# Reordering of the per-head normalisation of the retention output across the tensor, vector and scalar engines

A Trainium2 kernel in raw Bass, reviewed for correctness before it was run.

## The reference

~~~python
import math
import jax, jax.numpy as jnp
from jax import lax
import numpy as np
D_MODEL = 1024
BATCH = 1
SEQ = 256
DEPTH = 2
N_A = DEPTH // 2
N_B = DEPTH - N_A
D_FF = ((8 * D_MODEL // 3) + 255) // 256 * 256
RET_DK = 256
RET_HEADS = D_MODEL // RET_DK
RET_DV = 2 * D_MODEL // RET_HEADS
RET_CHUNK = 128
RET_ROT_BASE = 10000.0
ATT_HD = 64
ATT_QH = D_MODEL // ATT_HD
ATT_KVH = ATT_QH // 8
ATT_G = ATT_QH // ATT_KVH
WINDOW = 128
ROPE_THETA = 10000.0
NORM_EPS = 1e-6
NEG_INF = -1e30
kernel_name = "yoco_retention_swa_sink_macaron"
def rms_norm(x, g):
    xf = x.astype(jnp.float32)
    y = xf * lax.rsqrt(jnp.mean(xf * xf, axis=-1, keepdims=True) + NORM_EPS)
    return (y * g.astype(jnp.float32)).astype(x.dtype)
def swiglu(h, w_in, w_out):
    gate, up = jnp.split(h @ w_in, 2, axis=-1)
    return (jax.nn.silu(gate) * up) @ w_out
def rope_half(x):
    s, d = x.shape[1], x.shape[-1]
    inv_freq = 1.0 / (ROPE_THETA ** (jnp.arange(0, d, 2, dtype=jnp.float32) / d))
    ang = jnp.arange(s, dtype=jnp.float32)[:, None] * inv_freq[None, :]
    cos, sin = jnp.cos(ang)[None, :, None, :], jnp.sin(ang)[None, :, None, :]
    xf = x.astype(jnp.float32)
    x1, x2 = xf[..., : d // 2], xf[..., d // 2:]
    return jnp.concatenate([x1 * cos - x2 * sin, x2 * cos + x1 * sin], axis=-1).astype(x.dtype)
def retnet_rotate(x):
    b, s, h, d = x.shape
    freq = 1.0 / (RET_ROT_BASE ** jnp.linspace(0.0, 1.0, d // 2, dtype=jnp.float32))
    ang = jnp.arange(s, dtype=jnp.float32)[:, None] * freq[None, :]
    cos, sin = jnp.cos(ang)[None, :, None, :], jnp.sin(ang)[None, :, None, :]
    xp = x.reshape(b, s, h, d // 2, 2)
    xe, xo = xp[..., 0], xp[..., 1]
    return jnp.stack([xe * cos - xo * sin, xo * cos + xe * sin], axis=-1).reshape(b, s, h, d)
def retention(h, w_in, w_out):
    b, s, _ = h.shape
    nc = s // RET_CHUNK
    dq = RET_HEADS * RET_DK
    dv = RET_HEADS * RET_DV
    q, k, v, g = jnp.split(h @ w_in, [dq, 2 * dq, 2 * dq + dv], axis=-1)
    q = retnet_rotate(q.astype(jnp.float32).reshape(b, s, RET_HEADS, RET_DK))
    k = retnet_rotate(k.astype(jnp.float32).reshape(b, s, RET_HEADS, RET_DK)) * (RET_DK ** -0.5)
    v = v.astype(jnp.float32).reshape(b, s, RET_HEADS, RET_DV)
    log_gamma = jnp.log(1.0 - 2.0 ** (-5.0 - jnp.arange(RET_HEADS, dtype=jnp.float32)))
    n = jnp.arange(RET_CHUNK, dtype=jnp.float32)
    diff = n[:, None] - n[None, :]
    decay_mask = jnp.where(diff[None] >= 0,
                           jnp.exp(jnp.maximum(diff, 0.0)[None] * log_gamma[:, None, None]), 0.0)
    xi = jnp.exp((n[:, None] + 1.0) * log_gamma[None, :])[:, :, None]
    zeta = jnp.exp((RET_CHUNK - 1.0 - n[:, None]) * log_gamma[None, :])[:, :, None]
    chunk_decay = jnp.exp(RET_CHUNK * log_gamma)[:, None, None]
    def to_chunks(t):
        return jnp.moveaxis(t.reshape(b, nc, RET_CHUNK, RET_HEADS, t.shape[-1]), 1, 0)
    def step(state, qkv):
        qc, kc, vc = qkv
        scores = jnp.einsum('bchd,bmhd->bhcm', qc, kc) * decay_mask
        inner = jnp.einsum('bhcm,bmhe->bche', scores, vc)
        cross = jnp.einsum('bchd,bhde->bche', qc, state) * xi
        state = state * chunk_decay + jnp.einsum('bmhd,bmhe->bhde', kc * zeta, vc)
        return state, inner + cross
    state0 = jnp.zeros((b, RET_HEADS, RET_DK, RET_DV), jnp.float32)
    _, out = lax.scan(step, state0, (to_chunks(q), to_chunks(k), to_chunks(v)))
    out = jnp.moveaxis(out, 0, 1).reshape(b, s, RET_HEADS, RET_DV)
    out = out * lax.rsqrt(jnp.mean(out * out, axis=-1, keepdims=True) + NORM_EPS)
    out = out.reshape(b, s, dv).astype(h.dtype) * jax.nn.silu(g)
    return out @ w_out
def shared_kv(x, kv_norm, kv_w, k_norm):
    b, s, _ = x.shape
    k, v = jnp.split(rms_norm(x, kv_norm) @ kv_w, 2, axis=-1)
    k = rope_half(rms_norm(k.reshape(b, s, ATT_KVH, ATT_HD), k_norm))
    v = v.reshape(b, s, ATT_KVH, ATT_HD)
    return k, v
def window_attention(h, k, v, w_q, q_norm, sinks, w_o):
    b, s, _ = h.shape
    nb = s // WINDOW
    q = rope_half(rms_norm((h @ w_q).reshape(b, s, ATT_QH, ATT_HD), q_norm))
    qb = jnp.moveaxis(q.reshape(b, nb, WINDOW, ATT_KVH, ATT_G, ATT_HD), 1, 0)
    def band(t):
        prev = jnp.pad(t, ((0, 0), (WINDOW, 0), (0, 0), (0, 0)))[:, :s]
        cur = t.reshape(b, nb, WINDOW, ATT_KVH, ATT_HD)
        prev = prev.reshape(b, nb, WINDOW, ATT_KVH, ATT_HD)
        return jnp.moveaxis(jnp.concatenate([prev, cur], axis=2), 1, 0)
    kb, vb = band(k), band(v)
    qi = jnp.arange(WINDOW)[:, None]
    kj = jnp.arange(2 * WINDOW)[None, :]
    rel = qi + WINDOW - kj
    sink_logits = jnp.broadcast_to(
        sinks.astype(jnp.float32).reshape(ATT_KVH, ATT_G)[None, :, :, None, None],
        (b, ATT_KVH, ATT_G, WINDOW, 1))
    scale = ATT_HD ** -0.5
    def block(args):
        qx, kx, vx, blk = args
        sc = jnp.einsum('bqkgd,bjkd->bkgqj', qx.astype(jnp.float32), kx.astype(jnp.float32)) * scale
        valid = (rel >= 0) & (rel < WINDOW) & (blk * WINDOW + kj - WINDOW >= 0)
        sc = jnp.where(valid[None, None, None], sc, NEG_INF)
        p = jax.nn.softmax(jnp.concatenate([sc, sink_logits], axis=-1), axis=-1)[..., :-1]
        return jnp.einsum('bkgqj,bjkd->bqkgd', p.astype(vx.dtype), vx)
    o = lax.map(block, (qb, kb, vb, jnp.arange(nb)))
    o = jnp.moveaxis(o, 0, 1).reshape(b, s, ATT_QH * ATT_HD)
    return o @ w_o
def setup_inputs(seed: int = 0) -> dict:
    key = jax.random.key(seed)
    ks = jax.random.split(key, 20)
    f32 = jnp.float32
    def w(k, shape, fan_in):
        return jax.random.normal(k, shape, f32) * (fan_in ** -0.5)
    def gain(k, shape):
        return 1.0 + 0.02 * jax.random.normal(k, shape, f32)
    return {
        "x": jax.random.normal(ks[0], (BATCH, SEQ, D_MODEL), f32),
        "ffn1_norm": gain(ks[1], (DEPTH, D_MODEL)),
        "ffn1_w_in": w(ks[2], (DEPTH, D_MODEL, 2 * D_FF), D_MODEL),
        "ffn1_w_out": w(ks[3], (DEPTH, D_FF, D_MODEL), D_FF),
        "mix_norm": gain(ks[4], (DEPTH, D_MODEL)),
        "ffn2_norm": gain(ks[5], (DEPTH, D_MODEL)),
        "ffn2_w_in": w(ks[6], (DEPTH, D_MODEL, 2 * D_FF), D_MODEL),
        "ffn2_w_out": w(ks[7], (DEPTH, D_FF, D_MODEL), D_FF),
        "ret_w_in": w(ks[8], (N_A, D_MODEL, 2 * RET_HEADS * RET_DK + 2 * RET_HEADS * RET_DV), D_MODEL),
        "ret_w_out": w(ks[9], (N_A, RET_HEADS * RET_DV, D_MODEL), RET_HEADS * RET_DV),
        "kv_norm": gain(ks[10], (D_MODEL,)),
        "kv_w": w(ks[11], (D_MODEL, 2 * ATT_KVH * ATT_HD), D_MODEL),
        "k_norm": gain(ks[12], (ATT_HD,)),
        "attn_w_q": w(ks[13], (N_B, D_MODEL, ATT_QH * ATT_HD), D_MODEL),
        "q_norm": gain(ks[14], (N_B, ATT_HD)),
        "attn_sinks": 0.1 * jax.random.normal(ks[15], (N_B, ATT_QH), f32),
        "attn_w_o": w(ks[16], (N_B, ATT_QH * ATT_HD, D_MODEL), ATT_QH * ATT_HD),
    }
def reference(x, ffn1_norm, ffn1_w_in, ffn1_w_out, mix_norm, ffn2_norm, ffn2_w_in, ffn2_w_out,
              ret_w_in, ret_w_out, kv_norm, kv_w, k_norm, attn_w_q, q_norm, attn_sinks, attn_w_o):
    k_sh, v_sh = None, None
    for i in range(DEPTH):
        x = x + 0.5 * swiglu(rms_norm(x, ffn1_norm[i]), ffn1_w_in[i], ffn1_w_out[i])
        hm = rms_norm(x, mix_norm[i])
        if i < N_A:
            x = x + retention(hm, ret_w_in[i], ret_w_out[i])
        else:
            j = i - N_A
            x = x + window_attention(hm, k_sh, v_sh, attn_w_q[j], q_norm[j], attn_sinks[j], attn_w_o[j])
        x = x + 0.5 * swiglu(rms_norm(x, ffn2_norm[i]), ffn2_w_in[i], ffn2_w_out[i])
        if i == N_A - 1:
            k_sh, v_sh = shared_kv(x, kv_norm, kv_w, k_norm)
    return x
_drawn_inputs = setup_inputs
def setup_inputs(seed=0):
    import zlib
    import numpy as np
    out = dict(_drawn_inputs(seed))
    spreads = {}
    factors = {'ffn1_norm': 3.987,
     'ffn2_norm': 5.566,
     'kv_norm': 8.0,
     'k_norm': 8.0,
     'q_norm': 8.0,
     'attn_sinks': 8.0}
    for name, (base, spread) in spreads.items():
        noise = np.random.default_rng([zlib.crc32(name.encode()), seed]).standard_normal(out[name].shape)
        drawn = base * np.exp(spread * noise) if base else spread * noise
        out[name] = __import__('jax').numpy.asarray(drawn.astype(out[name].dtype))
    for name, factor in factors.items():
        out[name] = (out[name] * factor).astype(out[name].dtype)
    return out
~~~

## The kernel before

This version passed the check below.

Parts that the change does not touch are left out, as marked.

~~~python
import numpy as np
import concourse.bass as bass
from concourse import mybir
F32 = mybir.dt.float32
F32R = mybir.dt.float32r
I32 = mybir.dt.int32
ALU = mybir.AluOpType
ACT = mybir.ActivationFunctionType
AX = mybir.AxisListType
ds = bass.ds
P = 128
T = 256
D = 1024
DT = D // P
F = ((8 * D // 3) + 255) // 256 * 256
FT = F // P
GROUPS = FT // 2
EPS = 1e-6
SQRT_SCALE = 9.0 / 64.0
V_SCALE = (64.0 / 9.0) ** 2
HEADS_R, DK, DV = 4, 256, 512
YT = HEADS_R * DV // P
HEADS_Q, HD, KVH = 16, 64, 2
CH = 8
NEG = -1e30
TWO_0A, TWO_0B, OWN_0, OWN_1, TWO_1A, TWO_1B = range(6)
SOFTMAXES = [(0, 1, 0, 4), (0, 1, 4, 4), (0, 0, 0, CH), (1, 0, 0, CH), (1, 1, 0, 4), (1, 1, 4, 4)]
SCALED_BY_ACT = (TWO_0A, TWO_0B)
K_BANK = 6
Q_T_BANKS = ((1, 3), (2, 3))
SCORE_BANKS = ((4, 5), (6, 7), (4, 5), (4, 5), (6, 7), (1, 2))
P_T_BANKS = ((0, 1), (6, 7), (0, 1), (7, 0), (2, 1), (1, 2))
VALUE_BANKS = (0, 0, 7, 0)
WO_BANKS = (3, 4, 5, 6)
WARM_UP = 9
SLOTS = 4
UNIT = 2048
OUT_UNIT = FT // 2 * P
PHASES = [("in", 0, 22), ("out", 0, 16), ("ret", 0, 24), ("ret_out", 0, 8), ("in", 1, 22), ("out", 1, 16),
# ... lines 40 to 44 left out
UNITS = _n
# ... lines 46 to 50 left out
NORMS = 6
KV_GAIN = 6
FFN_NORM = (0, 2, 3, 5)
RET, ATT = 1, 4
LATE_NORMS = (0, 5)
HEAD_SUMS = HEADS_R
CREDIT = 2
# ... lines 58 to 74 left out
def trunk(nc, x_t, gains, w_in, w_out, w_ret, w_ret_out, w_kv, w_q, w_o, rot, decay, rope, head_gains,
# ... lines 76 to 141 left out
    ps = nc.alloc_psum_tensor("ps", [P, 8, 512], F32)
    SUM, FIRST_SUM = 7, 3
# ... lines 144 to 198 left out
    with nc.Block() as block:
# ... lines 200 to 244 left out
        def _(act):
# ... lines 246 to 277 left out
                nc.scalar.activation(tmp[:, g % 2, 0:512], tmp[:, g % 2, 0:512], ACT.Silu).then_inc(in_silu, 1)
            def first_groups(f):
                u, c = FIRST["in", f], GROUPS * f
                lo_halves(u, 0, c + 1)
                split(u + 4)
                split(u + 5)
                lo_halves(u + 2, 1, c + 2)
                split(u + 6)
                silu_gate(0, c + 1)
                silu_gate(1, c + 2)
                split(u + 7)
            def out_evac(n, d, done, units, scale, i=0, per=0, bank=None):
                c = DT * n + d + 1 + per * i
                bank = 4 + d % 2 if bank is None else bank
                early = units[:1] if n == RET and d == 0 else ()
                for u in early:
                    split(u)
                act.wait_ge(used, done + 4 * i)
                act.wait_ge(x_done, c)
                nc.scalar.activation(tmp[:, d % 2, 0:T], ps[:, bank, T:2 * T], ACT.Copy,
                                     scale=scale).then_inc(out_lo_half, 1)
                first = units[len(early):1] if d < DT - 2 else ()
                for u in first:
                    split(u, i)
                if n + 1 < NORMS:
                    h_hi_tile(n + 1, d, i, per)
                for u in units[len(early) + len(first):]:
                    split(u, i)
            def ffn(f):
                m, u = FFN_NORM[f], FIRST["in", f]
                late = f in (0, 3)
                if late:
                    first_groups(f)
                    in_evac(f, 2)
                else:
                    in_evac(f, 0)
                with act.Fori(1 if late else 0, 4) as i:
                    in_evac(f, 1, i)
                    in_evac(f, 2, i)
                if f == 2:
                    act.wait_ge(mask_loaded, 48)
                    nc.scalar.activation(mask_r[:], mask[:], ACT.Copy)
                    nc.scalar.activation(ident_r[:], ident[:], ACT.Copy).then_inc(masks_ready, 1)
                    for d in range(DT):
                        nc.scalar.activation(h_kv[:, d, 0:T], x[:, d, :], ACT.Copy,
                                             scale=gain[:, KV_GAIN * DT + d:KV_GAIN * DT + d + 1]).then_inc(kvh_hi, 1)
                in_evac(f, 9)
                in_evac(f, 10)
                if f == 2:
                    act.wait_ge(used, FIRST["kv", 0] + 1)
                    act.wait_ge(r_ready, 1)
                    for t in range(2):
                        nc.scalar.activation(kv_nat[:, t, :], ps[:, 6 + t, 0:KVH * HD], ACT.Copy,
                                             scale=r_col[:, 2 * t:2 * t + 1]).then_inc(kv_copied, 1)
                    for t in range(2):
                        nc.scalar.activation(v_sb[:, :, t, :],
                                             ps[:, 6 + t, KVH * HD:2 * KVH * HD].rearrange("p (g e) -> p g e", g=KVH),
                                             ACT.Copy, scale=r_col[:, 2 * t:2 * t + 1]).then_inc(v_ready, 1)
                    split(FIRST["kv", 0] + 4)
                u = FIRST["out", f]
                with act.Fori(0, 3) as i:
                    out_evac(m, 0, u + 2, (u + 4, u + 5), 0.5, i, 2)
                    out_evac(m, 1, u + 4, (u + 6, u + 7), 0.5, i, 2)
                out_evac(m, 6, u + 14, (u + 16, u + 17), 0.5)
                if f < 3:
                    out_evac(m, 7, u + 16, (u + 18, u + 19), 0.5)
            def ret_head(c):
                u = FIRST["ret", 0] + 6 * c
                def lo_half(j):
                    act.wait_ge(used, u + (1, 2, 5, 6)[j])
                    b = (0, 2, 2, 0)[j]
                    if j >= 2:
                        act.wait_ge(rot_ready, 2 * c + j - 1)
                    t = tmp[:, j % 2, 0:512].rearrange("p (a n) -> p a n", a=2)
                    nc.scalar.activation(t, ps[:, b:b + 2, T:2 * T], ACT.Copy).then_inc(pair_lo_half, 1)
                def silu(j):
                    act.wait_ge(g_scaled, 2 * c + j - 1)
                    act.wait_ge(y_done, c + 1)
                    t = tmp[:, j % 2, 0:512].rearrange("p (a n) -> p a n", a=2)
                    nc.scalar.activation(gate[:, 2 * (j - 2):2 * (j - 2) + 2, :], t, ACT.Silu).then_inc(g_silu, 1)
                lo_half(0)
                split(u + 4)
                lo_half(1)
                split(u + 5)
                if c:
                    store_y(c - 1)
                split(u + 6)
                act.wait_ge(used, u + 4)
                nc.scalar.activation(v_nat[:], ps[:, 0:2, :], ACT.Copy).then_inc(v_copied, 1)
                split(u + 7)
                lo_half(2)
                split(u + 8)
                silu(2)
                lo_half(3)
                split(u + 9)
                silu(3)
                act.wait_ge(pv_done, c + 1)
                act.wait_ge(sum_added, added_for(RET) + c)
                nc.scalar.activation(y_sq[:].rearrange("p (b a) n -> p b (a n)", b=2), ps[:, 5:7, :],
                                     ACT.Square).then_inc(y_squared, 1)
            def store_y(c):
                act.wait_ge(y_done, c + 2)
                nc.scalar.activation(y_t[:, 4 * c:4 * c + 4, 0:T], y_f[:], ACT.Copy).then_inc(y_hi, 1)
            def keys_to_rows():
                act.wait_ge(kt_done, 1)
                nc.scalar.activation(k_t[:].rearrange("p g (t n) -> p t g n", t=2),
                                     ps[:, K_BANK, :].rearrange("p (t g n) -> p t g n", t=2, g=KVH),
                                     ACT.Copy).then_inc(kt_ready, 1)
            def squares(c, t):
                act.wait_ge(q_done[1] if (c, t) == (1, 0) else roped[c][t], 1)
                nc.scalar.activation(q_sq[c][:, t, :], ps[:, 2 * c + t, :], ACT.Square).then_inc(q_squared[c][t], 1)
            def heads_to_rows(c, t):
                act.wait_ge(qt_done[c][t], 1)
                nc.scalar.activation(q_t[c][:, :, t * P:(t + 1) * P],
                                     ps[:, Q_T_BANKS[c][t], :].rearrange("p (a n) -> p a n", a=4),
                                     ACT.Copy).then_inc(qt_ready[c][t], 1)
            def exps(e):
                c, b, h0, n = SOFTMAXES[e]
                s = (s_two if b else s_own)[c]
                act.wait_ge(max_ready, e + 1)
                for j in range(h0, h0 + n):
                    nc.scalar.activation(s[:, j, :], scores(e, j), ACT.Exp, bias=sm[:, e, 1, j:j + 1],
                                         scale=hs[2 + c][:, CH * b + j:CH * b + j + 1],
                                         accum_out=sm[:, e, 3, j:j + 1])
                nc.scalar.activation(sm[:, e, 2, h0:h0 + n], sm[:, e, 2, h0:h0 + n], ACT.Exp).then_inc(exp_done, 1)
            def scaled_p(e):
                c, b, h0, n = SOFTMAXES[e]
                s = (s_two if b else s_own)[c]
                act.wait_ge(sums_ready, e + 1)
                for j in range(h0, h0 + n):
                    ins = nc.scalar.activation(s[:, j, :], s[:, j, :], ACT.Copy, scale=sm[:, e, 4, j:j + 1])
                ins.then_inc(p_scaled, 1)
            def rows_of_p(e, r):
                c, b, h0, n = SOFTMAXES[e]
                pt = pt_two if b else pt_own
                heads = 4 // (1 + b)
                first = h0 + heads * r
                if c:
                    act.wait_ge(o_done[first // 4], 2)
                act.wait_ge(pt_done[e][r], 1)
                nc.scalar.activation(pt[:, first:first + heads, :, :],
                                     ps[:, P_T_BANKS[e][r], :].rearrange("p (a k n) -> p a k n", a=heads, n=P),
                                     ACT.Copy).then_inc(pt_ready[e][r], 1)
            def output_hi(k):
                act.wait_ge(o_done[k], 2)
                nc.scalar.activation(o_t[:, 2 * k:2 * k + 2, 0:T],
                                     ps[:, VALUE_BANKS[k], :].rearrange("p (a n) -> p a n", a=2),
                                     ACT.Copy).then_inc(o_hi[k], 1)
            def attention():
                u, v = FIRST["wo", 0], FIRST["in", 3]
                keys_to_rows()
                squares(0, 1)
                heads_to_rows(0, 1)
                exps(TWO_0A)
                exps(TWO_0B)
                split(u)
                squares(0, 0)
                heads_to_rows(0, 0)
                scaled_p(TWO_0A)
                scaled_p(TWO_0B)
                squares(1, 0)
                exps(OWN_0)
                heads_to_rows(1, 0)
                rows_of_p(TWO_0A, 0)
                rows_of_p(TWO_0A, 1)
                rows_of_p(TWO_0B, 0)
                rows_of_p(TWO_0B, 1)
                squares(1, 1)
                heads_to_rows(1, 1)
                rows_of_p(OWN_0, 0)
                rows_of_p(OWN_0, 1)
                split(u + 1)
                output_hi(0)
                exps(OWN_1)
                exps(TWO_1A)
                output_hi(1)
# ... lines 454 to 487 left out
            for c in range(HEADS_R):
                ret_head(c)
            store_y(HEADS_R - 1)
            u = FIRST["ret_out", 0]
            for d in range(DT):
# ... lines 493 to 498 left out
        def _(dve):
# ... lines 500 to 635 left out
            def last_tile():
                dve.wait_ge(used, UNITS)
                nc.vector.scalar_tensor_tensor(x[:, 7, :], ps[:, 5, 0:T], 0.5, x[:, 7, :], ALU.mult,
                                               ALU.add).then_inc(x_done, 1)
            def rope_(src, a, b, n, which, t):
                cos, sin, half = same(tables[:, which, 0, t, :], n), tables[:, which, 1, t, :], HD // 2
                nc.vector.tensor_tensor(a, src, cos, ALU.mult)
                for k in range(2):
                    o, w = k * half, (1 - k) * half
                    ins = nc.vector.tensor_tensor(b[:, :, o:o + half], src[:, :, w:w + half],
                                                  same(sin[:, o:o + half], n), ALU.mult)
                chain.step(ins)
                return nc.vector.tensor_tensor(a, a, b, ALU.add)
            def per_head(ap, n):
                return ap.rearrange("p (g a) -> p g a", a=1).broadcast_to([P, n, HD])
            def shared_k():
                dve.wait_ge(kv_copied, 2)
                dve.wait_ge(tables_ready, 4)
                k = kv_nat[:].rearrange("p t (h e) -> p t h e", h=KVH)
                ss, sv, sr = (z[:, 0:2 * KVH] for z in hs[:3])
                chain.step(nc.vector.tensor_tensor(k_a[:], k, k, ALU.mult))
                chain.step(nc.vector.tensor_reduce(ss, k_a[:].rearrange("p t h e -> p (t h) e"), AX.X, ALU.add))
                chain.step(nc.vector.tensor_scalar(sv, ss, V_SCALE / HD, V_SCALE * EPS, ALU.mult, ALU.add))
                rsqrt(sv, ss, sr)
                for t in range(2):
                    chain.step(nc.vector.tensor_tensor(k[:, t], k[:, t], per_head(sr[:, KVH * t:KVH * (t + 1)], KVH),
                                                       ALU.mult))
                    chain.step(rope_(k[:, t], k_a[:, t], k_b[:, t], KVH, 1, t))
                for v in range(2):
                    ins = nc.vector.tensor_copy(k_twice[:, :, :, v, :], k_a[:])
                ins.then_inc(k2_ready, 1)
            def q_rope(c, t):
                src = ps[:, 2 * c + t, :].rearrange("p (h e) -> p h e", h=CH)
                a, b = (z[:, t, :].rearrange("p (h e) -> p h e", h=CH) for z in (q_a, q_b))
                if c:
                    dve.wait_ge(qt_done[0][t], 1)
                if t == c:
                    dve.wait_ge(used, FIRST["wq", 0] + 2 * c + 2)
                else:
                    dve.wait_ge(q_done[c], 1)
                if (c, t) == (1, 0):
                    dve.wait_ge(q_squared[c][t], 1)
                rope_(src, a, b, CH, 0, t).then_inc(roped[c][t], 1)
            def token_columns():
                dve.wait_ge(sum_done, sums_before(ATT) + 1)
                nc.vector.tensor_scalar(col_v[:], ps[:, SUM, T:T + 4], EPS * HD / D, EPS * EPS * HD, ALU.mult,
                                        ALU.add).then_inc(sum_read, 1)
                dve.wait_ge(sum_read, sums_before(ATT) + 1)
            def q_scale(c, first, n):
                cols = slice(CH * first, CH * (first + n))
                ss, sv, sr = hs[0][:, cols], hs[1][:, cols], hs[2 + c][:, cols]
                for t in range(first, first + n):
                    dve.wait_ge(q_squared[c][t], 1)
                chain.step(nc.vector.tensor_reduce(
                    ss, q_sq[c][:, first:first + n, :].rearrange("p t (h e) -> p (t h) e", h=CH), AX.X, ALU.add))
                for t in range(first, first + n):
                    ins = nc.vector.tensor_scalar(hs[1][:, CH * t:CH * (t + 1)], hs[0][:, CH * t:CH * (t + 1)],
                                                  col_v[:, 2 * t:2 * t + 1], V_SCALE, ALU.add, ALU.mult)
                chain.step(ins)
                rsqrt(sv, ss, sr)
            def ret_head(c):
                u = FIRST["ret", 0] + 6 * c
                t2 = [tmp[:, j, 0:512].rearrange("p (a n) -> p a n", a=2) for j in range(2)]
                def add_halves(j):
                    dve.wait_ge(pair_lo_half, 4 * c + j + 1)
                    b = (0, 2, 2, 0)[j]
                    nc.vector.tensor_tensor(t2[j % 2], ps[:, b:b + 2, 0:T], t2[j % 2], ALU.add).then_inc(pair_free, 1)
                    dve.wait_ge(pair_free, 4 + 4 * c + j + 1)
                def rotate(j, dst, cs):
                    t = t2[j % 2]
                    nc.vector.tensor_tensor(rot_a[:], t, same(cs[:, 0, :], 2), ALU.mult)
                    nc.vector.tensor_tensor(rot_b[:, 0, :], t[:, 1, :], cs[:, 1, :], ALU.mult)
                    chain.step(nc.vector.tensor_tensor(rot_b[:, 1, :], t[:, 0, :], cs[:, 1, :], ALU.mult))
                    nc.vector.tensor_tensor(dst[:, 0, :], rot_a[:, 0, :], rot_b[:, 0, :], ALU.subtract)
                    nc.vector.tensor_tensor(dst[:, 1, :], rot_a[:, 1, :], rot_b[:, 1, :],
                                            ALU.add).then_inc(rot_ready, 1)
                    dve.wait_ge(rot_ready, 2 * c + j + 1)
                def scale_gate(j):
                    nc.vector.tensor_tensor(t2[j % 2], t2[j % 2], same(r_row[:], 2), ALU.mult).then_inc(g_scaled, 1)
                add_halves(0)
                if c == 0:
                    scaled_tables()
                rotate(0, q_rot, q_cs)
                split(u + 4)
                if c:
                    norm_y(c - 1)
                add_halves(1)
                rotate(1, k_rot, ret_cs)
                split(u + 5)
                if c:
                    store_y(c - 1)
                split(u + 6)
                split(u + 7)
                add_halves(2)
                scale_gate(2)
                dve.wait_ge(score_done, c + 1)
                nc.vector.tensor_tensor(s_mask[:, 0:T], ps[:, 4, 0:T], decay_s[:, c, :], ALU.mult)
                nc.vector.tensor_tensor(s_mask[:, T:T + P], ps[:, 4, T:T + P], decay_s[:, c, 0:P],
                                        ALU.mult).then_inc(masked, 1)
                split(u + 8)
                add_halves(3)
                scale_gate(3)
                split(u + 9)
            def norm_y(c):
                n = sums_before(RET) + 1 + c + 1
                dve.wait_ge(sum_done, n)
                nc.vector.tensor_scalar(n_v[:], ps[:, SUM, 0:T], V_SCALE / DV, V_SCALE * EPS, ALU.mult, ALU.add).then_inc(sum_read, 1)
                dve.wait_ge(sum_read, n)
                rsqrt(n_v[:], n_t[:], r_head[:])
                chain.step(nc.vector.tensor_tensor(y_f[:].rearrange("p (b a) n -> p b a n", b=2),
                                                   ps[:, 5:7, :].rearrange("p b (a n) -> p b a n", a=2),
                                                   r_head[:].rearrange("p (b a n) -> p b a n", b=1, a=1)
                                                   .broadcast_to([P, 2, 2, T]), ALU.mult))
                dve.wait_ge(g_silu, 2 * c + 2)
                nc.vector.tensor_tensor(y_f[:], y_f[:], gate[:], ALU.mult).then_inc(y_done, 1)
                dve.wait_ge(y_done, c + 2)
            def store_y(c):
                dve.wait_ge(y_hi, c + 1)
                nc.vector.tensor_tensor(y_t[:, 4 * c:4 * c + 4, T:2 * T], y_f[:],
                                        y_t[:, 4 * c:4 * c + 4, 0:T].bitcast(F32), ALU.subtract).then_inc(y_lo, 1)
            def scaled_tables():
                token_sums(RET)
                token_scale(RET)
                dve.wait_ge(rot_loaded, 32)
                r2 = same(r_row[:], 2)
                chain.step(nc.vector.tensor_tensor(q_cs[:], ret_cs[:], r2, ALU.mult))
                chain.step(nc.vector.scalar_tensor_tensor(ret_cs[:], q_cs[:], float(DK) ** -0.5, r2,
                                                          ALU.mult, ALU.mult))
            def retention():
                for c in range(HEADS_R):
                    ret_head(c)
                norm_y(HEADS_R - 1)
                store_y(HEADS_R - 1)
                u = FIRST["ret_out", 0]
                for d in range(DT):
                    out_evac(RET, d, (u + 4 + d,), 1.0, bank=d)
            def softmax_front(e):
                c, b, h0, n = SOFTMAXES[e]
                mx, neg, sk = (sm[:, e, k, h0:h0 + n] for k in range(3))
                heads = slice(CH * c + h0, CH * c + h0 + n)
                dve.wait_ge(s_done, e + 1)
                chain.step(nc.vector.tensor_reduce(mx.rearrange("q (i p) -> q i p", p=2), scores_by_head(e), AX.X,
                                                   ALU.max))
                chain.step(nc.vector.tensor_tensor(mx, mx, hs[2 + c][:, CH * b + h0:CH * b + h0 + n], ALU.mult))
                chain.step(nc.vector.scalar_tensor_tensor(neg, mx, -1.0, neg_sinks[:, heads], ALU.mult, ALU.min))
                nc.vector.tensor_tensor(sk, sinks[:, heads], neg, ALU.add).then_inc(max_ready, 1)
            def softmax_sums(e):
                c, b, h0, n = SOFTMAXES[e]
                dve.wait_ge(exp_done, e + 1)
                sk, den, rden = (sm[:, e, k, h0:h0 + n] for k in (2, 3, 4))
                chain.step(nc.vector.tensor_tensor(den, den, sk, ALU.add))
                return nc.vector.reciprocal(rden, den)
            def softmax_back(e):
                c, b, h0, n = SOFTMAXES[e]
                s = (s_two if b else s_own)[c][:, h0:h0 + n, :]
                chain.step(softmax_sums(e))
                nc.vector.tensor_tensor(
                    s, s, sm[:, e, 4, h0:h0 + n].rearrange("p (g a) -> p g a", a=1).broadcast_to([P, n, keys(e)]),
                    ALU.mult).then_inc(p_ready, 1)
            def out_lo(k):
                dve.wait_ge(o_hi[k], 1)
                dst = o_t[:, 2 * k:2 * k + 2, :]
                nc.vector.tensor_tensor(dst[:, :, T:2 * T],
                                        ps[:, VALUE_BANKS[k], :].rearrange("p (a n) -> p a n", a=2),
                                        dst[:, :, 0:T].bitcast(F32), ALU.subtract).then_inc(o_lo[k], 1)
            def add_wo_tile(d):
                if d < DT - 2:
                    dve.wait_ge(tile_done, d // 2 + 1)
                else:
                    dve.wait_ge(used, FIRST["wo", 0] + 4)
                nc.vector.tensor_tensor(x[:, d, :], x[:, d, :], wo_tile(d), ALU.add).then_inc(x_done, 1)
            def attention():
                u, v = FIRST["wo", 0], FIRST["in", 3]
                dve.wait_ge(mask_loaded, 48)
                q_rope(0, 1)
                token_columns()
                q_scale(0, 1, 1)
                nc.vector.tensor_scalar(neg_sinks[:], sinks[:], -1.0, None, ALU.mult)
# ... lines 814 to 917 left out
        def _(pe):
# ... lines 919 to 948 left out
                if g == (2 if m in LATE_NORMS else 1):
                    pe.wait_ge(sum_read, sums_before(m) + 1)
                for part in range(2):
                    if u + part > 2 or not isinstance(i, int):
                        pe.wait_ge(lo_ready, u + part + 1 + 4 * i)
                    for k in range(4):
                        kt = 4 * part + k
                        if u + part < 2:
                            if k < 3:
                                pe.wait_ge(first_lo, kt - part + 1)
                            else:
                                pe.wait_ge(lo_ready, part + 1)
                        if u + part == 2 and k in (0, 2) and isinstance(i, int):
                            if k:
                                pe.wait_ge(lo_ready, 3)
                            else:
                                pe.wait_ge(half_lo, 1)
                        if g == 0:
                            pe.wait_ge(h_lo, DT * m + kt + 1)
                        for o in range(4):
                            last = weight_block(4 * (g % 2) + o, (u + part) % SLOTS, 4 * k + o, h[:, kt, :],
                                                kt == 0, kt == DT - 1)
                        if g == 0 and kt == 5 and m not in LATE_NORMS:
                            norm_sum(m)
                        if m in LATE_NORMS and g == 1 and kt == 4 and isinstance(i, int):
                            pe.wait_ge(in_free, CREDIT + GROUPS * f + 1)
                            norm_sum(m)
                    if part == 0:
                        last.then_inc(used, 1)
                last.then_inc(used, 1)
            def ffn(f):
                m = FFN_NORM[f]
                in_group(f, 0)
                late = f in (0, 3)
                if late:
                    in_group(f, 1)
                    in_group(f, 2)
                with pe.Fori(1 if late else 0, (GROUPS - 1) // 2) as i:
                    in_group(f, 1, i)
                    in_group(f, 2, i)
                if f == 2:
                    shared_kv()
                pe.wait_ge(in_free, CREDIT + GROUPS * f + GROUPS - 1)
                pairs = DT // 2 - (f == 3)
                with pe.Fori(0, pairs) as i:
                    for d in range(2):
                        out_tile(f, d, i)
                if f == 3:
                    out_tile(f, 0, pairs)
                    out_tile(f, 1, pairs, whole_block)
            def out_tile(f, d, i, block=weight_block):
                m, u0 = FFN_NORM[f], FIRST["out", f]
                pe.wait_ge(x_done, DT * m + d + 1 + 2 * i)
                for part in range(2):
                    u = u0 + 2 * d + part
                    pe.wait_ge(lo_ready, u + 1 + 4 * i)
                    for b in range(FT // 2):
                        k = FT // 2 * part + b
                        if d == 0 and k in (0, 10, 18, 20):
                            pe.wait_ge(a_ready, CREDIT + GROUPS * f + {0: 5, 10: 9, 18: 10, 20: 11}[k])
                        last = block(4 + d, u % SLOTS, b, act_t[:, k, :], k == 0, k == FT - 1)
                    last.then_inc(used, 1)
            def shared_kv():
                u = FIRST["kv", 0]
                pe.wait_ge(in_free, CREDIT + GROUPS * 2 + GROUPS - 1)
                pe.wait_ge(kvh_lo, DT)
                pe.wait_ge(lo_ready, u + 1)
                for t in range(2):
                    for k in range(DT):
                        last = token_block(ps[:, 6 + t, 0:2 * KVH * HD], u % SLOTS, slice(256 * k, 256 * (k + 1)),
                                           h_kv[:, k, :], t, k == 0, k == DT - 1)
                last.then_inc(used, 1)
            def pair(u, banks, i):
                pe.wait_ge(lo_ready, u + 1 + 12 * i)
                for k in range(DT):
                    if u == FIRST["ret", 0]:
                        pe.wait_ge(h_lo, DT * RET + k + 1)
                    for o in range(2):
                        last = weight_block(banks + o, u % SLOTS, 2 * k + o, h[:, k, :], k == 0, k == DT - 1)
                last.then_inc(used, 1)
            def ret_head(hh, i):
                u, c = FIRST["ret", 0] + 6 * hh, hh + 2 * i
                pe.wait_ge(pair_free, 4 * c + 4)
                pair(u, 0, i)
                head_sum(c)
                pair(u + 1, 2, i)
                pe.wait_ge(pair_free, 4 + 4 * c + 1)
                for part in range(2):
                    pe.wait_ge(lo_ready, u + 3 + part + 12 * i)
                    for t in range(2):
                        for k in range(4):
                            kt = 4 * part + k
                            last = token_block(ps[:, t, :], (u + 2 + part) % SLOTS, slice(512 * k, 512 * (k + 1)),
                                               h[:, kt, :], t, kt == 0, kt == DT - 1)
                    last.then_inc(used, 1)
                pe.wait_ge(pair_free, 4 + 4 * c + 2)
                pair(u + 4, 2, i)
                pe.wait_ge(rot_ready, 2 * c + 2)
                for kb in range(2):
                    for e in range(2):
                        last = matmul(ps[:, 4, T * kb:T + P * kb], k_rot[:, e, kb * P:(kb + 1) * P],
                                      q_rot[:, e, kb * P:T], e == 0, e == 1)
                last.then_inc(score_done, 1)
                pe.wait_ge(v_copied, c + 1)
                pair(u + 5, 0, i)
                pe.wait_ge(masked, c + 1)
                pe.wait_ge(y_done, c + 1)
                for e in range(4):
                    o = ps[:, 5 + e // 2, T * (e % 2):T * (e % 2 + 1)]
                    matmul(o, v_nat[:, 0, e * P:(e + 1) * P], s_mask[:, 0:T], True, False)
                    last = matmul(o[:, P:T], v_nat[:, 1, e * P:(e + 1) * P], s_mask[:, T:T + P], False, True)
                last.then_inc(pv_done, 1)
            def head_sum(c):
                pe.wait_ge(sum_added, added_for(RET) + c)
                pe.wait_ge(sum_read, sums_before(RET) + c)
                matmul(ps[:, SUM, 0:T], ones[:], sq_sum[:], True, True).then_inc(sum_done, 1)
            def retention():
                with pe.Fori(0, 2) as i:
                    ret_head(0, i)
                    ret_head(1, i)
                u0 = FIRST["ret_out", 0]
                half = YT - YT // HEADS_R
                pe.wait_ge(pair_free, 4 + 4 * HEADS_R)
                pe.wait_ge(y_lo, HEADS_R - 1)
                for d in range(4):
                    pe.wait_ge(lo_ready, u0 + d + 1)
                    for k in range(half):
                        weight_block(d, (u0 + d) % SLOTS, k, y_t[:, k, :], k == 0, False)
                    if d == 0:
                        head_sum(HEADS_R)
                pe.wait_ge(y_lo, HEADS_R)
                for d in range(DT):
                    if d >= 4:
                        pe.wait_ge(lo_ready, u0 + d + 1)
                    for k in range(half if d < 4 else 0, YT):
                        last = weight_block(d, (u0 + d) % SLOTS, k, y_t[:, k, :], k == 0, k == YT - 1)
                    last.then_inc(used, 1)
            def q_tiles(c, t, kts=range(DT)):
                u = FIRST["wq", 0] + 2 * c
                for kt in kts:
                    part, k = kt // 4, kt % 4
                    if k == 0:
                        pe.wait_ge(lo_ready, u + part + 1)
                    if (c, t) == (0, 1):
                        pe.wait_ge(h_lo, DT * ATT + kt + 1)
                    last = token_block(ps[:, 2 * c + t, :], (u + part) % SLOTS, slice(512 * k, 512 * (k + 1)),
                                       h[:, kt, :], t, kt == 0, kt == DT - 1)
                    if k == 3 and t == c:
                        last.then_inc(used, 1)
                    elif kt == DT - 1:
                        last.then_inc(q_done[c], 1)
            def key_transposes():
                pe.wait_ge(k2_ready, 1)
                pe.wait_ge(v_ready, 2)
                pe.wait_ge(mask_loaded, 48)
                for t in range(2):
                    for g in range(KVH):
                        o = (2 * t + g) * P
                        last = nc.tensor.transpose(ps[:, K_BANK, o:o + P],
                                                   k_twice[:, t, g, :, :].rearrange("p k e -> p (k e)"), ident[:])
                last.then_inc(kt_done, 1)
            def q_transposes(c, t):
                pe.wait_ge(roped[c][t], 1)
                for p in range(4):
                    last = nc.tensor.transpose(ps[:, Q_T_BANKS[c][t], p * P:(p + 1) * P],
                                               q_a[:, t, p * P:(p + 1) * P], ident[:])
                last.then_inc(qt_done[c][t], 1)
            def masks(e):
                c, b, h0, n = SOFTMAXES[e]
                own = mask_r[:] if b else mask_r[:, P:2 * P]
                for bank in SCORE_BANKS[e]:
                    matmul(ps[:, bank, 0:n // 2 * keys(e)].rearrange("p (a n) -> p a n", a=n // 2), ident_r[:],
                           same(own, n // 2), True, False)
            def head_scores(e):
                c, b, h0, n = SOFTMAXES[e]
                pe.wait_ge(qt_ready[c][b], 1)
                for j in range(h0, h0 + n):
                    rows = slice(j % 2 * HD, (j % 2 + 1) * HD)
                    last = matmul(scores(e, j), q_t[c][rows, j // 2, b * P:(b + 1) * P], k_t[rows, c, 0:keys(e)],
                                  False, j >= h0 + n - 2)
# ... lines 1129 to 1275 left out
def kernel(**inputs):
# ... lines 1277 to 1309 left out
    for name, arr in arrays.items():
        arr = np.ascontiguousarray(arr)
        feeds[f"{name}_dram"] = arr
        args.append(nc.dram_tensor(f"{name}_dram", arr.shape, mybir.dt.from_np(arr.dtype), kind="ExternalInput").ap())
    out = nc.dram_tensor("out_dram", (P, DT, T), F32, kind="ExternalOutput").ap()
# ... lines 1315 to 1319 left out
~~~

## The change

The change delays the normalisation of the previous retention head inside the current head's work. The tensor engine forms the sum of squares after the value projection instead of between the first two projections. The vector engine runs `norm_y` and `store_y` after rotating both the query and the key and splitting four weight units. The scalar engine's half of `store_y` follows `lo_half(2)`, so the rotations and weight splits that feed the next matmuls no longer queue behind the normalisation.

~~~diff
--- before.py
+++ after.py
@@ -358,15 +358,15 @@
                 lo_half(0)
                 split(u + 4)
                 lo_half(1)
                 split(u + 5)
-                if c:
-                    store_y(c - 1)
                 split(u + 6)
                 act.wait_ge(used, u + 4)
                 nc.scalar.activation(v_nat[:], ps[:, 0:2, :], ACT.Copy).then_inc(v_copied, 1)
                 split(u + 7)
                 lo_half(2)
+                if c:
+                    store_y(c - 1)
                 split(u + 8)
                 silu(2)
                 lo_half(3)
                 split(u + 9)
@@ -716,17 +716,16 @@
                 if c == 0:
                     scaled_tables()
                 rotate(0, q_rot, q_cs)
                 split(u + 4)
-                if c:
-                    norm_y(c - 1)
                 add_halves(1)
                 rotate(1, k_rot, ret_cs)
                 split(u + 5)
-                if c:
-                    store_y(c - 1)
                 split(u + 6)
                 split(u + 7)
+                if c:
+                    norm_y(c - 1)
+                    store_y(c - 1)
                 add_halves(2)
                 scale_gate(2)
                 dve.wait_ge(score_done, c + 1)
                 nc.vector.tensor_tensor(s_mask[:, 0:T], ps[:, 4, 0:T], decay_s[:, c, :], ALU.mult)
@@ -1029,9 +1028,8 @@
             def ret_head(hh, i):
                 u, c = FIRST["ret", 0] + 6 * hh, hh + 2 * i
                 pe.wait_ge(pair_free, 4 * c + 4)
                 pair(u, 0, i)
-                head_sum(c)
                 pair(u + 1, 2, i)
                 pe.wait_ge(pair_free, 4 + 4 * c + 1)
                 for part in range(2):
                     pe.wait_ge(lo_ready, u + 3 + part + 12 * i)
@@ -1040,8 +1038,9 @@
                             kt = 4 * part + k
                             last = token_block(ps[:, t, :], (u + 2 + part) % SLOTS, slice(512 * k, 512 * (k + 1)),
                                                h[:, kt, :], t, kt == 0, kt == DT - 1)
                     last.then_inc(used, 1)
+                head_sum(c)
                 pe.wait_ge(pair_free, 4 + 4 * c + 2)
                 pair(u + 4, 2, i)
                 pe.wait_ge(rot_ready, 2 * c + 2)
                 for kb in range(2):
~~~

## The check

The check is the build for the chip, then a run in the instruction-level simulator with its race detector on. The run must end, and the outputs must be finite and agree with the reference within bounds. The ways it can end:

A. it passes
B. a data race: two accesses to the same memory (SBUF, PSUM or DRAM) that nothing orders, a PSUM bank conflict among them
C. a semaphore race: a wait that different increments can meet, or an increment or clear that is not ordered with a wait and can change what the wait sees
D. deadlock or hang: instructions wait on each other for ever, whether the build finds the cycle, the simulator stops, or the run times out
E. NaN or inf turns up in an output or on the way
F. wrong values: finite, but they differ from the reference by more than the check allows
G. a read of memory that was never written or still holds another tile's data, or an access out of bounds
H. the build refuses the kernel: no space, an operand or instruction that the hardware rules do not allow, or a check of the builder such as low-precision accumulation
I. the chip stops the program with an error

## The review, before the run

No arithmetic, operand, shape or buffer changes. Only the place of `head_sum`, `norm_y` and the two `store_y` calls moves, so the risk is a wait cycle or an ordering that depended on the old place.

**Head 0, the tightest new dependency.** `head_sum(0)` is the RET token sum itself.
- The vector engine runs `add_halves(0)`, then `scaled_tables()`. That call needs this sum, which the tensor engine now issues only after both value units.
- Before it, the tensor engine needs `pair_free` 5, which `add_halves(0)` supplies before `scaled_tables`.
- It also needs `lo_ready` u+3 and u+4, meaning units u+2 and u+3 are split. The FFN tail covers them: `out_evac(m, 7, u + 16, (u + 18, u + 19), 0.5)`, with `out` 16 units long and `ret` next. The vector side is hidden but must match for `lo_ready`.
- `split(u + 4)` is not needed for the values, so there is no cycle.

**Heads 1 to 3, wait graph.**
- Tensor engine: pair u, pair u+1, `pair_free` 4c+5, values, `head_sum(c)`, `pair_free` 4c+6, pair u+4.
- `head_sum(c)` needs `sum_added` for head c-1, which starts from the square at the end of the scalar engine's previous head. It also needs `sum_read` of `sums_before(RET) + c`: `token_sums` for c=1, `norm_y(c-2)` afterwards. Both come from earlier heads.
- Vector engine: `add_halves(1)`, `rotate(1)` and splits u+4 to u+7 now precede `norm_y(c-1)`. Split u+7 needs four units used, and the values finish before `head_sum`.
- Vector `store_y(c-1)` waits `y_hi` c, from a scalar store now after `lo_half(2)`. `lo_half(2)` needs `used` u+5 and `rot_ready` 2c+1.
- Pair u+4 needs `lo_ready` u+5, the sum, and `add_halves(1)`. All precede `norm_y` on the vector engine or come from elsewhere.
- The scalar store then waits `y_done` c+1, which `norm_y(c-1)` gives before the vector engine blocks on `y_hi`. `add_halves(2)` follows, and `lo_half(2)` has already run. The order closes.

**PSUM.**
- Bank 7: each write waits `sum_read`, each read waits `sum_done`. The value groups in banks 0 and 1 are closed at `kt == DT - 1` before `head_sum` starts its group.
- Banks 5 and 6 stay occupied longer. The next write waits `y_done` c+1, and `norm_y` reads only after `sum_done`, which follows the scalar square.
- Banks 0 and 1: values after `add_halves(0)`, pair u+5 after `v_copied`.
- Banks 2 and 3: pair u+4 after `add_halves(1)`; the next head after `pair_free` 4c+4.
- Bank 4: `masked` from the previous head precedes the new scores.

**SBUF reuse.**
- `gate` lives longer, but `silu` still waits `y_done` c+1.
- `y_f` is rewritten only after vector `store_y`, which waits `y_hi`.
- `v_nat` is overwritten after `pv_done` from the previous head.
- `tmp[:, 0]` is overwritten by `lo_half(2)` after `rot_ready` 2c+1.
- `q_rot` and `k_rot` are rewritten after `score_done` c, seen in the previous head, so they never relied on `norm_y`.
- `s_mask` is written after `score_done` c+1, which follows the earlier PV matmuls in tensor order.
- `sq_sum` for head c cannot be produced until `pv_done`, after `head_sum(c)` has read it.

**Counts.** Each semaphore still receives the same increments per head from the same engine. `used` still runs u+1 to u+6, matching `(1, 2, 5, 6)` in `lo_half`. The order of splits on each engine is unchanged. The final `head_sum(HEADS_R)`, `norm_y(HEADS_R - 1)` and `store_y(HEADS_R - 1)` are untouched, and `y_lo` 3 still comes during head 3.

**Numerics and build.** The operations and operands are identical, with no new uninitialised read and no new instruction form.

**Least trust.** The three-way handoff among `head_sum(c)`, `lo_half(2)` and the two `store_y` halves deserves the least trust, with the hidden adder that produces `sum_added`. Its visible inputs are all available in time.

Chances: A 94%, B 2%, C 0.5%, D 2%, E 0.3%, F 0.5%, G 0.3%, H 0.3%, I 0.1%.
Forecast: A

## The result

The version failed with a data race.

~~~text
RaceCondition: Single-core race (core 0)
WRITE(tmp_88) without proper synchronization with prior op READ(tmp_88) which is Activation instruction #113, but this WRITE is only synchronized with Activation instructions through #111.
Prior Instruction I-997 : ACT Activation wait:S[y_done]>=1 out=[dt.float32@gate_59_set+512:[[1024, 128], [1, 512]]] in=[dt.float32@tmp_88_set+1024:[[2048, 128], [1, 512]], 0, 1, 0] func=ActivationFunctionType.Silu  update:S[g_silu]++1
Current Instruction I-1007 : ACT Activation wait:S[used]>=46 out=[dt.float32@tmp_88_set+1024:[[2048, 128], [1, 512]]] in=[dt.float32@ps_set+1280:[[4096, 128], [512, 2], [1, 256]], 0, 1, 0] func=ActivationFunctionType.Copy  update:S[pair_lo_half]++1
~~~

## The repair

A later version passed the same check. Against the failing version:

~~~diff
--- before.py
+++ after.py
@@ -340,18 +340,20 @@
                     out_evac(m, 1, u + 4, (u + 6, u + 7), 0.5, i, 2)
                 out_evac(m, 6, u + 14, (u + 16, u + 17), 0.5)
                 if f < 3:
                     out_evac(m, 7, u + 16, (u + 18, u + 19), 0.5)
             def ret_head(c):
                 u = FIRST["ret", 0] + 6 * c
                 def lo_half(j):
                     act.wait_ge(used, u + (1, 2, 5, 6)[j])
                     b = (0, 2, 2, 0)[j]
+                    if c and j < 2:
+                        act.wait_ge(g_silu, 2 * c)
                     if j >= 2:
                         act.wait_ge(rot_ready, 2 * c + j - 1)
                     t = tmp[:, j % 2, 0:512].rearrange("p (a n) -> p a n", a=2)
                     nc.scalar.activation(t, ps[:, b:b + 2, T:2 * T], ACT.Copy).then_inc(pair_lo_half, 1)
                 def silu(j):
                     act.wait_ge(g_scaled, 2 * c + j - 1)
                     act.wait_ge(y_done, c + 1)
                     t = tmp[:, j % 2, 0:512].rearrange("p (a n) -> p a n", a=2)
                     nc.scalar.activation(gate[:, 2 * (j - 2):2 * (j - 2) + 2, :], t, ACT.Silu).then_inc(g_silu, 1)
~~~

## Why

**Naming the two instructions.** The earlier one is a `Silu` that writes `gate_59_set+512` and waits `y_done` for 1. That is `silu(3)` with c = 0, because `gate[:, 2:4]` starts at element 512 and the wait is c + 1. It reads `tmp[:, 1, 0:512]`.

The later one is a `Copy` from `ps_set+1280`, which is bank 2 at column 256, into `tmp_88_set+1024`. That is `lo_half(1)`, since b is 2 and j % 2 is 1. It waits `used` for 46. With 22 + 16 = 38 units before the first `ret` unit, u is 44 for c = 1 and u + 2 is 46. So head 1's `lo_half(1)` overwrites the half of `tmp` that head 0's `silu(3)` read.

Both run on the scalar engine. The detector does not accept program order there; it wants a semaphore chain.

**What the wait proves after the change.** `used` 46 comes from `pair(u + 1, 2, i)` of head 1.
- Before it the tensor engine waited `pe.wait_ge(pair_free, 4 * c + 4)`, that is 8.
- The eighth increment is `add_halves(3)` of head 0, which waited for `pair_lo_half` 4 from head 0's `lo_half(3)`.
- The visible chain stops there. On the scalar engine `split(u + 9)` and `silu(3)` follow `lo_half(3)`.

This matches "through #111" against #113 if that split is one activation and the numbers count activations without the waits. The body of `split` is not printed.

**What the old order proved.** `head_sum(c)` stood between the two pairs, and it begins with `pe.wait_ge(sum_added, added_for(RET) + c)`. For c = 1 that sum is made from head 0's `Square`, which increments `y_squared` and is issued after `silu(3)` on the scalar engine. So `used` 46 implied `sum_added`, which implied the square, which implied `silu(3)`.

The wait for a sum thus also guarded `tmp[:, 1]`. Moving `head_sum(c)` behind the value projection left `pair(u + 1, ...)` without it. The adder between `y_squared` and `sum_added` is not printed; that link is inferred from the names and from the earlier version passing.

By reading, the tensor-engine move alone opens the gap. In the old order too, the scalar `store_y` came after `lo_half(1)`. The vector-engine moves do not feed `used` u + 2 of the same head. Neither has been tried apart (not run).

**The repair.** It adds `act.wait_ge(g_silu, 2 * c)` under `if c and j < 2:`. Each head increments `g_silu` twice, in `silu(2)` and `silu(3)`. So 2c means that every silu of the earlier heads has completed, and the next increment comes only in the current head's `silu(2)`, later in scalar order.

The wait names the reader that must finish, so it cures the missing order for heads 1 to 3. It adds no cycle, because both producers are earlier on the same engine.

Only `tmp[:, 1]` needed it. `tmp[:, 0]` was already covered, because `silu(2)` precedes `lo_half(3)`, which the `pair_free` chain reaches. Since `lo_half(0)` now waits first, the repeat in `lo_half(1)` adds nothing; either one should suffice (not run). The reordering itself was kept.

## On a chip

Harm looks unlikely: the Trainium skill's PSUM page says the ScalarE queue is strict FIFO, and by the code the `Square`, `lo_half(0)` and `split(u + 4)` lie between `silu(3)` and the overwriting `lo_half(1)`. The skill's ScalarE page has back-to-back ACTIVATEs overlapping by only about 93 ns, so the read should be long over. This is inference from those pages and the code; no chip run is shown.

## The review in hindsight

The review checked only half of the buffer: "`tmp[:, 0]` is overwritten by `lo_half(2)` after `rot_ready` 2c+1." It did not follow `tmp[:, 1]` from one head's `silu(3)` to the next head's `lo_half(1)`. That overwrite waits only `used` u + 2, the very increment whose predecessors the change rearranged.

The review had the missing link in hand. It wrote that `head_sum(c)` needs `sum_added` for head c-1, "which starts from the square at the end of the scalar engine's previous head". It used this to rule out a cycle, and did not ask which later accesses had been ordered by that wait while it preceded `pair(u + 1, 2, i)`.

Walking back from `lo_half(1)` through `pair(u + 1, 2, i)` to `pair_free` 4c + 4 ends at the previous `lo_half(3)`, before `silu(3)`. All of these lines are printed. The opening paragraph named "an ordering that depended on the old place" as a risk, but the least trust went to a handoff that was sound, and B got 2%.

## What to carry to other kernels

When a wait moves later on one engine, list every increment that used to come after it and now comes before it. For each instruction that waits on such an increment, ask what else the moved wait had proved, including about that instruction's own engine. Check every half of a rotating buffer from its last reader in one trip to its first writer in the next. The race detector can want a semaphore chain even between two instructions of one engine, as here, so a wait on the reader's own semaphore is sturdier than one borrowed from an unrelated handoff.
